# A change to a kernel

A Trainium2 kernel in raw Bass. Each change is traced through the code before it is run; then its result is given, and at the end why.

## The inputs

From the reference program:

~~~python
D_MODEL = 1024
BATCH = 1
SEQ = 1024
DEPTH = 1
CHUNK = 64
MEM_LEN = 256
W_A = D_MODEL
CONV_A = 3
W_B = D_MODEL
CONV_B = 31
W_X = D_MODEL
N_HEADS_X = 4
HEAD_DIM_X = W_X // N_HEADS_X
EPS = 1e-6
SPLIT_SIZES = (
    W_A, W_A, W_A, W_A,
    W_B, W_B, W_B,
    W_X, W_X,
    D_MODEL, D_MODEL, D_MODEL,
)
IN_COLS = sum(SPLIT_SIZES)
SPLIT_POINTS = tuple(int(v) for v in np.cumsum(SPLIT_SIZES)[:-1])
kernel_name = "hybrid_shortconv_conformer_memxattn_gated"
_drawn_inputs = setup_inputs
def setup_inputs(seed: int = 0) -> dict:
    key = jax.random.key(seed)
    ks = jax.random.split(key, 20)
    f32 = jnp.float32
    nrm = lambda k, shape: jax.random.normal(k, shape, f32)
    return {
        "x": nrm(ks[0], (BATCH, SEQ, D_MODEL)),
        "mem": nrm(ks[1], (BATCH, MEM_LEN, D_MODEL)),
        "norm_g": 1.0 + 0.02 * nrm(ks[2], (DEPTH, D_MODEL)),
        "w_in": nrm(ks[3], (DEPTH, D_MODEL, IN_COLS)) * D_MODEL ** -0.5,
        "conv_a_w": nrm(ks[4], (DEPTH, CONV_A, W_A)) * CONV_A ** -0.5,
        "w_out_a": nrm(ks[5], (DEPTH, W_A, D_MODEL)) * W_A ** -0.5,
        "conv_b_w": nrm(ks[6], (DEPTH, CONV_B, W_B)) * CONV_B ** -0.5,
        "conv_b_b": 0.02 * nrm(ks[7], (DEPTH, W_B)),
        "ln_b_g": 1.0 + 0.02 * nrm(ks[8], (DEPTH, W_B)),
        "ln_b_b": 0.02 * nrm(ks[9], (DEPTH, W_B)),
        "w_out_b": nrm(ks[10], (DEPTH, W_B, D_MODEL)) * W_B ** -0.5,
        "mem_norm_g": 1.0 + 0.02 * nrm(ks[11], (DEPTH, D_MODEL)),
        "w_kv": nrm(ks[12], (DEPTH, D_MODEL, 2 * W_X)) * D_MODEL ** -0.5,
        "w_out_x": nrm(ks[13], (DEPTH, W_X, D_MODEL)) * W_X ** -0.5,
        "w_o": nrm(ks[14], (DEPTH, D_MODEL, D_MODEL)) * D_MODEL ** -0.5,
        "final_g": 1.0 + 0.02 * nrm(ks[15], (D_MODEL,)),
    }
def setup_inputs(seed=0):
    import zlib
    import numpy as np
    out = dict(_drawn_inputs(seed))
    spreads = {}
    factors = {'norm_g': 4.085,
     'conv_b_b': 63.696,
     'ln_b_g': 64.0,
     'ln_b_b': 64.0,
     'mem_norm_g': 34.741,
     'final_g': 8.187}
    for name, (base, spread) in spreads.items():
        noise = np.random.default_rng([zlib.crc32(name.encode()), seed]).standard_normal(out[name].shape)
        drawn = base * np.exp(spread * noise) if base else spread * noise
        out[name] = __import__('jax').numpy.asarray(drawn.astype(out[name].dtype))
    for name, factor in factors.items():
        out[name] = (out[name] * factor).astype(out[name].dtype)
    return out
~~~

## The kernel

This version passes the check below. Parts that the changes do not touch are left out, as marked.

~~~python
import numpy as np
import concourse.bass as bass
from concourse import mybir
P = 128
D = 1024
S = 1024
MEM = 256
KB = D // P
SB = S // P
MB = MEM // P
HALF = 512
HEADS = 4
HEAD_DIM = D // HEADS
TAPS_A = 3
TAPS_B = 31
PAD_A = TAPS_A - 1
PAD_B = TAPS_B - 1
EPS = 1e-6
SCALE = float(HEAD_DIM) ** -0.5
COL_B_A, COL_C_A, COL_X_A, COL_Z_A, COL_VAL_B, COL_GATE_B, COL_Z_B, COL_Q, COL_Z_X, COL_G_A, COL_G_B, COL_G_X = range(12)
Q_B_IN = 0
Q_A_IN = Q_B_IN + KB
Q_A_OUT = Q_A_IN + 2 * KB
Q_B_Z = Q_A_OUT + KB
Q_B_OUT = Q_B_Z + KB // 2
# ... lines 26 to 30 left out
PC_CONV_A = 256
# ... lines 32 to 35 left out
PC_MEM_G = PC_LN_B + KB
PC_END = PC_MEM_G + KB
# ... lines 38 to 44 left out
def build(nc, x, mem, norm_g, w_in, conv_a_w, w_out_a, conv_b_w, conv_b_b, ln_b_g, ln_b_b, w_out_b,
# ... lines 46 to 48 left out
    with ctx:
        place = [(nc.sbuf_base + 31) // 32 * 32]
        def sbuf(name, shape, dtype, at=None):
# ... lines 52 to 57 left out
        u_hi = sbuf("u_hi", [P, KB, S], F32R)
        u_lo = sbuf("u_lo", [P, KB, S], F32R)
# ... lines 60 to 65 left out
        side = sbuf("side", [P, 2, S + 4], F32)
        shared = place[0]
        glu = sbuf("glu", [P, KB, PAD_B + S], F32)
# ... lines 69 to 76 left out
        spare = sbuf("spare", [P, S], F32)
        ident = sbuf("ident", [P, P], F32)
        ones = sbuf("ones", [P, P], F32)
        param = sbuf("param", [P, PC_END], F32)
        eps = sbuf("eps", [P, 1], F32)
        stat = sbuf("stat", [P, 48], F32)
        sumsq = stat[:, 0:8]
        rootms = stat[:, 8:16]
        rstd = stat[:, 16:24]
# ... lines 86 to 91 left out
        def psum(name):
            return ctx.enter_context(nc.psum_tensor(name, [P, S], F32))
        pair = [psum("pair0"), psum("pair1")]
        misc = ctx.enter_context(nc.psum_tensor("misc", [P, 4, HALF], F32))
        score = misc[:, :, :].rearrange("p b (s m) -> p (b s) m", m=MEM)
# ... lines 97 to 103 stand in the diff
            return [sem(name + "0"), sem(name + "1")]
        raw_loaded = sem2("raw_loaded")
        hi_done = sem2("hi_done")
        lo_done = sem2("lo_done")
        step_done = sem2("step_done")
        x_loaded = [sem(f"x_loaded{b}") for b in range(SB)]
        param_loaded = sem("param_loaded")
        const_done = sem("const_done")
        fills = sem("fills")
        param_turned = sem("param_turned")
        param_copied = sem("param_copied")
        sq_done = sem("sq_done")
        sq_odd_done = sem("sq_odd_done")
        root_done = sem("root_done")
        rstd_done = sem("rstd_done")
        x_scaled = sem("x_scaled")
        x_turned = sem("x_turned")
        u_hi_done = sem("u_hi_done")
        u_lo_done = sem("u_lo_done")
# ... lines 123 to 135 left out
        z_b_done = sem2("z_b_done")
# ... lines 137 to 143 left out
        b_a_done = sem("b_a_done")
        z_a_done = sem("z_a_done")
        y_a_product = sem("y_a_product")
        y_a_hi = sem("y_a_hi")
# ... lines 148 to 154 stand in the diff
        mem_rstd = sem("mem_rstd")
        mem_scaled = sem("mem_scaled")
        mem_turned = sem("mem_turned")
        mem_hi_done = sem("mem_hi_done")
# ... lines 159 to 176 left out
        pt_lo_done = sem("pt_lo_done")
        pv_done = sem("pv_done")
        y_x_product = sem("y_x_product")
        y_x_hi = sem("y_x_hi")
# ... lines 181 to 194 stand in the diff
        out_sq = sem("out_sq")
        out_root = sem("out_root")
        out_rstd = sem("out_rstd")
        out_ready = sem2("out_ready")
        out_stored = sem2("out_stored")
        w_in_t = w_in[0].rearrange("(k p) (g e) -> p k g e", p=P, e=P)
        w_kv_t = w_kv[0].rearrange("(k p) (g e) -> p k g e", p=P, e=P)
        w_out_t = {n: w[0].rearrange("(k p) (g e) -> p k g e", p=P, e=P)
                   for n, w in (("a", w_out_a), ("b", w_out_b), ("x", w_out_x))}
        w_o_rows = w_o[0].rearrange("(k p) e -> k p e", p=P)
# ... lines 205 to 207 left out
        def wait(engine, semaphore, count):
            if not (isinstance(count, int) and count == 0):
                engine.wait_ge(semaphore, count)
# ... lines 211 to 218 left out
        def _(sp):
            def load(slot, count, source):
                wait(sp, lo_done[slot], count)
                sp.dma_start(raw[:, slot, :].rearrange("p (k e) -> p k e", e=P), source).then_inc(raw_loaded[slot], 16)
# ... lines 223 to 234 stand in the diff
                load(0, Q_A_IN + c * 2, w_in_t[:, :, COL_C_A * KB + c, :])
                load(1, Q_A_IN + c * 2, w_in_t[:, :, COL_X_A * KB + c, :])
                load(0, Q_A_IN + c * 2 + 1, w_in_t[:, :, COL_B_A * KB + c, :])
                load(1, Q_A_IN + c * 2 + 1, w_in_t[:, :, COL_Z_A * KB + c, :])
            with sp.Fori(0, KB) as d:
                load(0, Q_A_OUT + d, w_in_t[:, :, COL_G_A * KB + d, :])
                load(1, Q_A_OUT + d, w_out_t["a"][:, :, d, :])
# ... lines 242 to 256 stand in the diff
                load(1, q, w_in_t[:, :, COL_Q * KB + h * 2, :])
                load(0, q + 1, w_kv_t[:, :, h * 2 + 1, :])
                load(1, q + 1, w_in_t[:, :, COL_Q * KB + h * 2 + 1, :])
                load(0, q + 2, w_kv_t[:, :, KB + h * 2, :])
                load(1, q + 2, w_in_t[:, :, COL_Z_X * KB + h * 2, :])
                load(0, q + 3, w_kv_t[:, :, KB + h * 2 + 1, :])
                load(1, q + 3, w_in_t[:, :, COL_Z_X * KB + h * 2 + 1, :])
            with sp.Fori(0, KB // 2) as i:
                load(0, Q_G_X + i, w_in_t[:, :, COL_G_X * KB + i * 2, :])
                load(1, Q_G_X + i, w_in_t[:, :, COL_G_X * KB + i * 2 + 1, :])
            sp.wait_ge(y_x_lo, 2 * HEADS)
            sp.wait_ge(prob_turned, HEADS)
            def x_out(i):
                for s in range(2):
# ... lines 271 to 283 stand in the diff
                        sp.wait_ge(lo_done[s], Q_FINAL)
                    wait(sp, out_ready[s], i)
                    sp.dma_start(raw[:, s, :], x_blocks[i * 2 + s]).then_inc(xres_loaded[s], 16)
            peeled(sp, SB // 2, residual)
            for s in range(2):
                sp.wait_ge(out_stored[s], 16 * (SB // 2))
# ... lines 290 to 294 left out
                                    pattern=[[-1, P]], channel_multiplier=1).then_inc(const_done, 1)
        @block.scalar
        def _(act):
            def w_round(slot, count):
# ... lines 299 to 344 stand in the diff
            def b_in(c):
                w_round(0, Q_B_IN + c + 1)
                wait(act, glu_done, c)
                act.activation(tile[:, 0, :], pair[0][:], ACT.Sigmoid).then_inc(gate_b_done, 1)
                w_round(1, Q_B_IN + c + 1)
            peeled(act, KB, b_in)
            act.wait_ge(conv_taps, 2 * TAPS_B)
            act.wait_ge(glu_done, KB)
            def a_in(c):
                q = Q_A_IN + c * 2
                w_round(0, q + 1)
                wait(act, y_a_product, c)
                act.activation(tile[:, 0, :], pair[0][:], ACT.Copy).then_inc(c_a_copied, 1)
                w_round(1, q + 1)
                w_round(0, q + 2)
                w_round(1, q + 2)
                wait(act, y_a_lo, c)
                act.activation(tile[:, 1, :], pair[1][:], ACT.Silu).then_inc(z_a_done, 1)
                act.wait_ge(y_a_product, c + 1)
                act.activation(y_hi[:, c, :], tile[:, 1, :], ACT.Copy).then_inc(y_a_hi, 1)
# ... lines 365 to 376 stand in the diff
                for s in range(2):
                    gate_out("a", Q_A_OUT, i, s)
                    for c in LN_AT[i * 2 + s]:
                        act.wait_ge(ln_centered, c + 1)
                        wait(act, ln_sqsum, c)
                        act.activation(misc2[:, 1, :], glu[:, c, PAD_B:], ACT.Square).then_inc(ln_squared, 1)
            act.wait_ge(var_done, 1)
            act.activation(side[:, 0, 0:S], misc2[:, 0, :], ACT.Sqrt, bias=eps[:, 0:1]).then_inc(ln_root, 1)
            act.wait_ge(stored["a"][0], 64)
            act.wait_ge(stored["a"][1], 64)
            def z_b(i, s):
                c = i * 2 + s
                act.wait_ge(step_done[s], Q_B_Z + i + 1)
                if s == 0:
                    wait(act, y_b_lo, i * 2)
                act.activation(tile[:, s, :], pair[s][:], ACT.Silu).then_inc(z_b_done[s], 1)
                act.wait_ge(ln_scaled, c + 1)
                act.activation(glu[:, c, PAD_B:], glu[:, c, PAD_B:], ACT.Silu,
                               scale=param[:, bass.ds(c + PC_LN_G, 1)],
                               bias=param[:, bass.ds(c + PC_LN_B, 1)]).then_inc(ln_swished, 1)
                act.wait_ge(y_b_product, c + 1)
                act.activation(y_hi[:, c, :], tile[:, s, :], ACT.Copy).then_inc(y_b_hi, 1)
# ... lines 399 to 407 left out
            for b in range(MB):
                act.wait_ge(mem_loaded[b], 16)
                act.activation(misc2[:, b, :], side[:, b, 0:D], ACT.Square,
                               accum_out=sumsq[:, b:b + 1]).then_inc(mem_sq, 1)
            act.wait_ge(mem_sq, MB)
            act.activation(rootms[:, 0:MB], sumsq[:, 0:MB], ACT.Sqrt, scale=1.0 / D,
                           bias=eps[:, 0:1]).then_inc(mem_root, 1)
# ... lines 415 to 427 left out
            def y_round(h):
                act.wait_ge(y_x_product, h * 2 + 2)
                for j in range(2):
                    act.activation(y_hi[:, h * 2 + j, :], tile[:, j, :], ACT.Copy).then_inc(y_x_hi, 1)
            def head(h):
                q = Q_ATT + h * 4
                def k_round(j):
                    w_round(0, q + j + 1)
                    act.activation(k_hi[:, j, :], pair[0][:, 0:MEM], ACT.Copy).then_inc(k_hi_done, 1)
                def q_round(j):
                    w_round(1, q + j + 1)
                    act.activation(y_hi[:, KB - 2 + j, :], pair[1][:], ACT.Copy).then_inc(q_hi_done, 1)
                def v_copy(j):
                    w_round(0, q + j + 3)
                    act.activation(v_turned[:], pair[0][:, 0:MEM], ACT.Copy).then_inc(v_copied, 1)
                def v_round(j):
                    act.wait_ge(v_turned_back, h * 2 + j + 1)
                    act.activation(v_hi[:, :, j * P:(j + 1) * P],
                                   pair[0][:, HALF:HALF + MEM].rearrange("p (b f) -> p b f", b=2),
                                   ACT.Copy).then_inc(v_hi_done, 1)
                def z_x(j):
                    w_round(1, q + j + 3)
                    wait(act, y_x_lo, h * 2)
                    act.activation(tile[:, j, :], pair[1][:], ACT.Silu).then_inc(z_x_done, 1)
# ... lines 452 to 465 left out
                for b in range(MB):
                    act.wait_ge(prob_turned, h + 1)
                    act.activation(y_hi[:, h * 2 + b, :], misc2[:, b, :], ACT.Copy).then_inc(pt_hi_done, 1)
                v_round(1)
                z_x(1)
            peeled(act, HEADS, head)
            y_round(HEADS - 1)
            with act.Fori(0, KB // 2) as i:
# ... lines 474 to 489 stand in the diff
            act.wait_ge(step_done[0], Q_FINAL)
            act.wait_ge(merged_done[0], KB // 2)
            act.wait_ge(merged_done[1], KB // 2 - 1)
            merged_round(0, 0, slice(0, KB - 1), [early_hi])
            act.wait_ge(merged_done[1], KB // 2)
# ... lines 495 to 497 left out
            def finish(i, s):
                b = i * 2 + s
                act.wait_ge(resid_done[s], i + 1)
                act.activation(misc2[:, s, :], raw[:, s, :], ACT.Square,
                               accum_out=sumsq[:, bass.ds(b, 1)]).then_inc(out_sq, 1)
                act.wait_ge(out_sq, b + 1)
                act.activation(rootms[:, bass.ds(b, 1)], sumsq[:, bass.ds(b, 1)], ACT.Sqrt, scale=1.0 / D,
                               bias=eps[:, 0:1]).then_inc(out_root, 1)
                act.wait_ge(out_ready[s], i + 1)
# ... lines 507 to 512 left out
            for s in range(2):
                finish(SB // 2 - 1, s)
        @block.vector
        def _(dve):
            def w_rest(slot, count):
                dve.wait_ge(hi_done[slot], count + 1)
                dve.tensor_tensor(w_lo[:, slot, :], raw[:, slot, :], w_hi[:, slot, :].bitcast(F32),
                                  ALU.subtract).then_inc(lo_done[slot], 1)
            dve.memset(eps[:], EPS).then_inc(fills, 1)
# ... lines 522 to 544 stand in the diff
                dve.scalar_tensor_tensor(out=u_lo[:, k, half(g)], in0=misc[:, n % 4, :],
                                         scalar=param[:, PC_NORM_G + k:PC_NORM_G + k + 1],
# ... lines 547 to 565 stand in the diff
                if source is not None:
                    dve.scalar_tensor_tensor(out=sums, in0=source, scalar=weight, in1=sums, op0=ALU.mult,
                                             op1=ALU.add).then_inc(counted, 1)
                elif tap == 0:
                    dve.tensor_scalar(sums, glu[:, c, 0:S], weight, param[:, bass.ds(c + PC_CONV_BIAS, 1)],
                                      ALU.mult, ALU.add).then_inc(counted, 1)
                elif tap < TAPS_B - 1:
                    dve.scalar_tensor_tensor(out=sums, in0=glu[:, c, tap:tap + S], scalar=weight, in1=sums,
                                             op0=ALU.mult, op1=ALU.add).then_inc(counted, 1)
                else:
                    dve.scalar_tensor_tensor(out=glu[:, c, PAD_B:], in0=glu[:, c, PAD_B:], scalar=weight,
                                             in1=sums, op0=ALU.mult, op1=ALU.add).then_inc(counted, 1)
# ... lines 578 to 581 left out
            def two_convs_at(c, first, n, sums, done):
                for t in range(n):
                    for s in range(2):
                        conv_tap(c + s, first + t, sums[s], done + (2 * t + s),
                                 source=glu[:, c + s, bass.ds(first + t, S)])
            def b_in(c, taps=lambda part: None):
# ... lines 588 to 591 left out
                dve.wait_ge(step_done[1], c + (Q_B_IN + 1))
                dve.tensor_tensor(glu[:, c, PAD_B:], pair[1][:], tile[:, 0, :], ALU.mult).then_inc(glu_done, 1)
# ... lines 594 to 606 left out
            def a_in(i):
                for s in range(2):
# ... lines 609 to 626 left out
                    wait(dve, conv_a_done, c * TAPS_A)
                    dve.tensor_tensor(side[:, 1, PAD_A:PAD_A + S], pair[1][:], tile[:, 0, :],
                                      ALU.mult).then_inc(cx_done, 1)
                    dve.wait_ge(cx_done, c + 1)
                    for tap in range(TAPS_A):
                        weight = param[:, bass.ds(c + (PC_CONV_A + tap * KB), 1)]
                        wait(dve, conv_a_done, c * TAPS_A + tap)
                        if tap == 0:
                            dve.tensor_scalar(tile[:, 0, :], side[:, 1, 0:S], weight, None,
                                              ALU.mult).then_inc(conv_a_done, 1)
                        else:
                            dve.scalar_tensor_tensor(out=tile[:, 0, :], in0=side[:, 1, tap:tap + S],
                                                     scalar=weight, in1=tile[:, 0, :], op0=ALU.mult,
                                                     op1=ALU.add).then_inc(conv_a_done, 1)
# ... lines 641 to 643 left out
                    dve.wait_ge(conv_a_done, c * TAPS_A + TAPS_A)
                    dve.tensor_tensor(tile[:, 0, :], pair[0][:], tile[:, 0, :], ALU.mult).then_inc(b_a_done, 1)
# ... lines 646 to 649 left out
                    dve.tensor_tensor(tile[:, 1, :], tile[:, 1, :], tile[:, 0, :], ALU.mult).then_inc(y_a_product, 1)
                    taps(3)
                    dve.wait_ge(y_a_hi, c + 1)
                    dve.tensor_tensor(y_lo[:, c, :], tile[:, 1, :], y_hi[:, c, :].bitcast(F32),
                                      ALU.subtract).then_inc(y_a_lo, 1)
            peeled(dve, KB // 2, a_in, last=True)
            def gate_out(branch, q, d, s, taps=lambda part: None):
                w_rest(0, d + (q + 1))
                taps(0)
                w_rest(1, d + (q + 1))
                dve.wait_ge(step_done[1], d + (q + 1))
# ... lines 661 to 666 stand in the diff
                    conv_tap(KB - 1, tap, side[:, 0, 0:S], taps_before + tap)
            def add_square(c):
                dve.wait_ge(ln_squared, c + 1)
                if c == 0:
                    dve.tensor_copy(side[:, 1, 0:S], misc2[:, 1, :]).then_inc(ln_sqsum, 1)
                else:
                    dve.wait_ge(ln_sqsum, c)
                    dve.tensor_tensor(side[:, 1, 0:S], misc2[:, 1, :], side[:, 1, 0:S], ALU.add).then_inc(ln_sqsum, 1)
            for d in range(KB):
                gate_out("a", Q_A_OUT, d, d % 2,
                         lambda part: last_conv(range(11 * d + 6 * part, min(11 * d + 6 + 5 * part, TAPS_B))))
                if d == 3:
                    dve.wait_ge(conv_taps, (KB - 1) * TAPS_B)
                    dve.wait_ge(conv6_taps, TAPS_B)
                    dve.tensor_tensor(side[:, 0, 0:S], glu[:, 0, PAD_B:], glu[:, 1, PAD_B:],
                                      ALU.add).then_inc(ln_sum, 1)
                    for c in range(2, KB):
                        dve.wait_ge(ln_sum, c - 1)
                        dve.tensor_tensor(side[:, 0, 0:S], side[:, 0, 0:S], glu[:, c, PAD_B:],
                                          ALU.add).then_inc(ln_sum, 1)
                if LN_AT[d]:
                    dve.wait_ge(mean_done, 1)
                for c in LN_AT[d]:
                    dve.tensor_tensor(glu[:, c, PAD_B:], misc2[:, 0, :], glu[:, c, PAD_B:],
                                      ALU.subtract).then_inc(ln_centered, 1)
# ... lines 692 to 695 left out
            dve.reciprocal(side[:, 1, 0:S], side[:, 0, 0:S]).then_inc(ln_rstd, 1)
            dve.wait_ge(ln_rstd, 1)
            def ln_scale(c):
                dve.scalar_tensor_tensor(out=glu[:, c, PAD_B:], in0=glu[:, c, PAD_B:], scalar=-1.0,
                                         in1=side[:, 1, 0:S], op0=ALU.mult, op1=ALU.mult).then_inc(ln_scaled, 1)
            def z_b(c, i, s, last=False):
                dve.wait_ge(z_b_done[s], i + 1)
                dve.wait_ge(ln_swished, c + 1)
                dve.tensor_tensor(tile[:, s, :], tile[:, s, :], glu[:, c, PAD_B:], ALU.mult).then_inc(y_b_product, 1)
# ... lines 705 to 748 left out
            def head(h):
# ... lines 750 to 756 left out
                def q_rest(j):
                    w_rest(1, q + j + 1)
                    dve.wait_ge(q_hi_done, h * 2 + j + 1)
                    dve.tensor_tensor(y_lo[:, KB - 2 + j, :], pair[1][:], y_hi[:, KB - 2 + j, :].bitcast(F32),
                                      ALU.subtract).then_inc(q_lo_done, 1)
                def v_rest(j):
                    dve.wait_ge(v_hi_done, h * 2 + j + 1)
                    dve.tensor_tensor(v_lo[:, :, j * P:(j + 1) * P],
                                      pair[0][:, HALF:HALF + MEM].rearrange("p (b f) -> p b f", b=2),
                                      v_hi[:, :, j * P:(j + 1) * P].bitcast(F32),
                                      ALU.subtract).then_inc(v_lo_done, 1)
# ... lines 768 to 779 left out
                dve.tensor_scalar(negpeak, peak, -SCALE, None, ALU.mult).then_inc(negpeak_done, 1)
# ... lines 781 to 783 left out
                dve.wait_ge(exp_done, h * SB + SB)
                dve.reciprocal(rstd[:, 0:SB], rowsum).then_inc(denom_done, 1)
                dve.wait_ge(denom_done, h + 1)
                for b in range(SB):
                    dve.tensor_scalar(prob[:, b // 4, b % 4, :], prob[:, b // 4, b % 4, :], rstd[:, b:b + 1],
                                      None, ALU.mult).then_inc(prob_done, 1)
                w_rest(1, q + 3)
                w_rest(0, q + 4)
                for b in range(MB):
                    dve.wait_ge(pt_hi_done, h * MB + b + 1)
                    dve.tensor_tensor(y_lo[:, h * 2 + b, :], misc2[:, b, :], y_hi[:, h * 2 + b, :].bitcast(F32),
                                      ALU.subtract).then_inc(pt_lo_done, 1)
                v_rest(1)
                w_rest(1, q + 4)
            peeled(dve, HEADS, head)
            for j in range(2):
                y_product(HEADS - 1, j)
            y_rest(HEADS - 1)
# ... lines 802 to 826 stand in the diff
                dve.wait_ge(hi[s], i + (Q_FINAL + 1) if count is None else count)
                dve.tensor_tensor(w_lo[:, s, :].rearrange("p (k e) -> p k e", e=P)[:, k, :],
                                  merged[:, k, bass.ds((i * 2 + s) * P, P)],
# ... lines 830 to 837 stand in the diff
            merged_rest(0, 0, slice(KB - 1, KB))
            merged_rest(0, 1)
            def finish(i, s):
                b = i * 2 + s
                dve.wait_ge(xres_loaded[s], i * 16 + 16)
                dve.wait_ge(step_done[s], i + (Q_FINAL + 1))
                dve.tensor_tensor(raw[:, s, :], pair[s][:], raw[:, s, :], ALU.add).then_inc(resid_done[s], 1)
                dve.wait_ge(out_root, b + 1)
                dve.reciprocal(rstd[:, bass.ds(b, 1)], rootms[:, bass.ds(b, 1)]).then_inc(out_rstd, 1)
                dve.wait_ge(out_rstd, b + 1)
# ... lines 848 to 854 stand in the diff
                        merged_rest(i + 1, s)
                    finish(i, s)
            peeled(dve, SB // 2, finish_pair, last=True)
        @block.tensor
        def _(pe):
            def block_product(slot, k, operand_hi, operand_lo, halves=(0, 1)):
                at = slice(k * P, (k + 1) * P)
                first, final = k == 0, k == KB - 1
                for weight, operand, opens, closes in ((w_hi, operand_hi, first, False),
                                                       (w_hi, operand_lo, False, False),
                                                       (w_lo, operand_hi, False, final)):
                    for b in halves:
                        last = pe.matmul(pair[slot][:, half(b)], weight[:, slot, at], operand[:, k, half(b)],
                                         start=opens, stop=closes)
                return last
            def step(slot, count, operand_hi, operand_lo):
                pe.wait_ge(lo_done[slot], count + 1)
                for k in range(KB):
                    last = block_product(slot, k, operand_hi, operand_lo)
                last.then_inc(step_done[slot], 1)
            pe.wait_ge(const_done, 2)
            pe.wait_ge(param_loaded, 16 * 8)
            for at, n in ((0, P), (P, TAPS_B * KB - P), (2 * P, PC_END - PC_CONV_A)):
                pe.transpose(pair[0][:, at:at + n], spare[0:n, at:at + P], ident[0:n, 0:n]).then_inc(param_turned, 1)
            def turn_x(g, k):
                n = g * KB + k
                if n >= 4:
                    pe.wait_ge(u_lo_done, n - 3)
                for j in range(4):
                    turned = pe.transpose(misc[:, n % 4, j * P:(j + 1) * P],
                                          glu[:, 4 * g + j, PAD_B + k * P:PAD_B + (k + 1) * P], ident[:])
                turned.then_inc(x_turned, 1)
            def half_step(slot, b):
                for k in range(KB):
                    last = block_product(slot, k, u_hi, u_lo, halves=(b,))
# ... lines 890 to 908 stand in the diff
            with pe.Fori(1, KB) as c:
                pe.wait_ge(gate_b_done, c)
                step(0, c + Q_B_IN, u_hi, u_lo)
                pe.wait_ge(glu_done, c)
                step(1, c + Q_B_IN, u_hi, u_lo)
            pe.wait_ge(gate_b_done, KB)
            def a_in(c):
                q = c * 2 + Q_A_IN
                wait(pe, b_a_done, c)
                step(0, q, u_hi, u_lo)
                if isinstance(c, int):
                    pe.wait_ge(glu_done, KB)
                wait(pe, z_a_done, c)
# ... lines 922 to 927 left out
            def gate_out(branch, q, d):
                wait(pe, gate_done[branch], d)
                step(0, d + q, u_hi, u_lo)
                if isinstance(d, int) and d == 0:
                    pe.wait_ge(z_a_done if branch == "a" else z_b_done[1], KB if branch == "a" else KB // 2)
                    pe.wait_ge(y_a_lo if branch == "a" else y_b_lo, KB)
                wait(pe, gated[branch], d)
                step(1, d + q, y_hi, y_lo)
# ... lines 936 to 939 left out
            def mean_of(source, target):
                for b in range(2):
                    last = pe.matmul(target[:, half(b)], ones[:], source[:, half(b)], start=True, stop=True)
                return last
            pe.wait_ge(fills, 4)
            pe.wait_ge(ln_sum, KB - 1)
# ... lines 946 to 955 stand in the diff
                for s in range(2):
                    pe.wait_ge(z_b_done[s], i)
                    step(s, i + Q_B_Z, u_hi, u_lo)
            pe.wait_ge(z_b_done[0], KB // 2)
            gate_out("b", Q_B_OUT, 0)
            with pe.Fori(1, 4) as d:
                gate_out("b", Q_B_OUT, d)
            pe.wait_ge(mem_scaled, MB)
            for k in range(KB):
                for b in range(MB):
                    turned = pe.transpose(score[:, k, b * P:(b + 1) * P], side[:, b, k * P:(k + 1) * P], ident[:])
# ... lines 967 to 969 left out
            pe.wait_ge(gate_done["b"], KB)
# ... lines 971 to 984 left out
            def head(h):
                q = h * 4 + Q_ATT
                first_head = isinstance(h, int) and h == 0
                def mem_step(j):
                    pe.wait_ge(lo_done[0], q + j + 1)
                    for k in range(KB):
                        at = slice(k * P, (k + 1) * P)
# ... lines 992 to 1021 left out
                for b in range(SB):
                    if b == SB // 2:
                        wait(pe, y_x_product, h * 2)
# ... lines 1025 to 1035 left out
                pe.wait_ge(prob_done, h * SB + SB)
# ... lines 1037 to 1047 left out
            def gate_x(i):
                for s in range(2):
                    if isinstance(i, int):
                        pe.wait_ge(v_lo_done if s == 0 else z_x_done, 2 * HEADS)
                    wait(pe, gate_x_done[s], i)
                    step(s, i + Q_G_X, u_hi, u_lo)
            peeled(pe, KB // 2, gate_x)
            pe.wait_ge(y_x_lo, 2 * HEADS)
            def x_out(i):
                for s in range(2):
                    if isinstance(i, int):
                        pe.wait_ge(gate_x_done[s], KB // 2)
                    wait(pe, gated_x[s], i)
# ... lines 1061 to 1067 stand in the diff
                    pe.wait_ge(lo_done[0], Q_FINAL + 1)
                last = block_product(0, k, u_hi, u_lo)
            last.then_inc(step_done[0], 1)
            pe.wait_ge(gated_x[1], KB // 2)
            step(1, Q_FINAL, u_hi, u_lo)
            with pe.Fori(1, SB // 2) as i:
                for s in range(2):
                    pe.wait_ge(resid_done[s], i)
                    step(s, i + Q_FINAL, u_hi, u_lo)
_INS = ["x", "mem", "norm_g", "w_in", "conv_a_w", "w_out_a", "conv_b_w", "conv_b_b", "ln_b_g", "ln_b_b",
        "w_out_b", "mem_norm_g", "w_kv", "w_out_x", "w_o", "final_g"]
# ... lines 1079 to 1091 left out
~~~

## The check

Each version is built for the chip and then run in the instruction-level simulator with its race detector on. The run must end, and the outputs must be finite and agree with the reference within bounds. A version can fail by a data race, a semaphore race, a deadlock, NaN or inf, wrong values, a read of memory that it has not written, or a refusal by the build. The simulator fills memory that was never written with NaN and refuses most reads of bytes that still belong to an earlier tile.

## Change 1, to the kernel above

~~~diff
--- before.py
+++ after.py
@@ -97,7 +97,7 @@
         misc2 = misc[:, :, :].rearrange("p (a b) f -> p a (b f)", a=2)
         prob = side[:, :, 0:S].rearrange("p a (s m) -> p a s m", m=MEM)
         part_a = nc.dram_tensor("part_a", (KB, P, S), F32).ap()
-        part_b = nc.dram_tensor("part_b", (KB, P, S), F32).ap()
+        part_ab = nc.dram_tensor("part_ab", (KB, P, S), F32).ap()
         def sem(name):
             return ctx.enter_context(nc.semaphore(name))
         def sem2(name):
@@ -148,7 +148,9 @@
         y_a_lo = sem("y_a_lo")
         gate_done = {"a": sem("gate_a_done"), "b": sem("gate_b_out_done")}
         gated = {"a": sem("gated_a"), "b": sem("gated_b")}
-        stored = {"a": sem2("stored_a"), "b": sem2("stored_b")}
+        stored = {"a": sem2("stored_a"), "b": sem2("stored_ab")}
+        part_a_loaded = sem("part_a_loaded")
+        joined = sem("joined")
         mem_loaded = sem2("mem_loaded")
         mem_sq = sem("mem_sq")
         mem_root = sem("mem_root")
@@ -181,14 +183,13 @@
         y_x_lo = sem("y_x_lo")
         gate_x_done = sem2("gate_x_done")
         parts_loaded = sem2("parts_loaded")
-        parts_added = sem("parts_added")
         gated_x = sem2("gated_x")
         merged_done = sem2("merged_done")
-        wo_loaded = sem("wo_loaded")
+        wo_loaded = sem2("wo_loaded")
         early_hi = sem("early_hi")
         early_lo = sem("early_lo")
-        wo_hi_done = sem("wo_hi_done")
-        wo_lo_done = sem("wo_lo_done")
+        wo_hi_done = sem2("wo_hi_done")
+        wo_lo_done = sem2("wo_lo_done")
         xres_loaded = sem2("xres_loaded")
         fg_loaded = sem("fg_loaded")
         resid_done = sem2("resid_done")
@@ -223,12 +224,26 @@
             def b_in(c):
                 load(0, Q_B_IN + c, w_in_t[:, :, COL_GATE_B * KB + c, :])
                 load(1, Q_B_IN + c, w_in_t[:, :, COL_VAL_B * KB + c, :])
-            for b in range(SB):
+            def load_x(b):
                 sp.dma_start(glu[:, b, PAD_B:], x_blocks[b]).then_inc(x_loaded[b], 16)
-                if b == 3:
-                    load(0, Q_B_IN, w_in_t[:, :, COL_GATE_B * KB, :])
-                if b == 5:
-                    load(1, Q_B_IN, w_in_t[:, :, COL_VAL_B * KB, :])
+            for b in range(SB // 2):
+                load_x(b)
+            conv_b_rows = conv_b_w[0].rearrange("j (k c) -> (j k) c", c=P)
+            sp.dma_start(spare[:, 0:P], conv_b_rows[0:P]).then_inc(param_loaded, 16)
+            sp.dma_start(spare[0:TAPS_B * KB - P, P:2 * P], conv_b_rows[P:TAPS_B * KB]).then_inc(param_loaded, 16)
+            at = 0
+            for source, n in ((conv_a_w[0].rearrange("j (k c) -> (j k) c", c=P), TAPS_A * KB),
+                              (norm_g.rearrange("l (k c) -> (l k) c", c=P), KB),
+                              (conv_b_b.rearrange("l (k c) -> (l k) c", c=P), KB),
+                              (ln_b_g.rearrange("l (k c) -> (l k) c", c=P), KB),
+                              (ln_b_b.rearrange("l (k c) -> (l k) c", c=P), KB),
+                              (mem_norm_g.rearrange("l (k c) -> (l k) c", c=P), KB)):
+                sp.dma_start(spare[at:at + n, 2 * P:3 * P], source).then_inc(param_loaded, 16)
+                at += n
+            load(0, Q_B_IN, w_in_t[:, :, COL_GATE_B * KB, :])
+            for b in range(SB // 2, SB):
+                load_x(b)
+            load(1, Q_B_IN, w_in_t[:, :, COL_VAL_B * KB, :])
             with sp.Fori(1, KB) as c:
                 b_in(c)
             with sp.Fori(0, KB) as c:
@@ -242,15 +257,22 @@
             with sp.Fori(0, KB // 2) as i:
                 load(0, Q_B_Z + i, w_in_t[:, :, COL_Z_B * KB + i * 2, :])
                 load(1, Q_B_Z + i, w_in_t[:, :, COL_Z_B * KB + i * 2 + 1, :])
-            for d in range(2):
+            for s in range(2):
+                sp.wait_ge(stored["a"][s], 16 * (KB // 2))
+            def b_out(d):
                 load(0, Q_B_OUT + d, w_in_t[:, :, COL_G_B * KB + d, :])
                 load(1, Q_B_OUT + d, w_out_t["b"][:, :, d, :])
+                wait(sp, joined, d)
+                sp.dma_start(spare[:], part_a[d]).then_inc(part_a_loaded, 16)
+            for d in range(2):
+                b_out(d)
             for b in range(MB):
                 sp.wait_ge(ln_scaled, KB)
                 sp.dma_start(side[:, b, 0:D], mem_blocks[b]).then_inc(mem_loaded[b], 16)
             with sp.Fori(2, KB) as d:
-                load(0, Q_B_OUT + d, w_in_t[:, :, COL_G_B * KB + d, :])
-                load(1, Q_B_OUT + d, w_out_t["b"][:, :, d, :])
+                b_out(d)
+            sp.wait_ge(joined, KB)
+            sp.dma_start(spare[:], final_g.rearrange("(a d) -> a d", a=1).to_broadcast([P, D])).then_inc(fg_loaded, 16)
             with sp.Fori(0, HEADS) as h:
                 q = Q_ATT + h * 4
                 load(0, q, w_kv_t[:, :, h * 2, :])
@@ -271,13 +293,10 @@
                     d = i * 2 + s
                     load(s, i + Q_X_OUT, w_out_t["x"][:, :, d, :])
                     wait(sp, merged_done[s], i)
-                    sp.dma_start(tile[:, s, :], part_a[d]).then_inc(parts_loaded[s], 16)
-                    sp.dma_start(side[:, s, 0:S], part_b[d]).then_inc(parts_loaded[s], 16)
-                    wait(sp, wo_lo_done, d)
-                    sp.dma_start(spare[:], w_o_rows[d]).then_inc(wo_loaded, 16)
+                    sp.dma_start(tile[:, s, :], part_ab[d]).then_inc(parts_loaded[s], 16)
+                    wait(sp, wo_lo_done[s], i)
+                    sp.dma_start(side[:, s, 0:S], w_o_rows[d]).then_inc(wo_loaded[s], 16)
             peeled(sp, KB // 2, x_out)
-            sp.wait_ge(merged_done[0], KB // 2)
-            sp.dma_start(side[:, 0, 0:D], final_g.rearrange("(a d) -> a d", a=1).to_broadcast([P, D])).then_inc(fg_loaded, 16)
             def residual(i):
                 for s in range(2):
                     if isinstance(i, int):
@@ -299,46 +318,42 @@
                 act.wait_ge(raw_loaded[slot], count * 16 + 16)
                 wait(act, step_done[slot], count)
                 act.activation(w_hi[:, slot, :], raw[:, slot, :], ACT.Copy).then_inc(hi_done[slot], 1)
-            conv_b_rows = conv_b_w[0].rearrange("j (k c) -> (j k) c", c=P)
-            act.dma_start(spare[:, 0:P], conv_b_rows[0:P]).then_inc(param_loaded, 16)
-            act.dma_start(spare[0:TAPS_B * KB - P, P:2 * P], conv_b_rows[P:TAPS_B * KB]).then_inc(param_loaded, 16)
-            at = 0
-            for source, n in ((conv_a_w[0].rearrange("j (k c) -> (j k) c", c=P), TAPS_A * KB),
-                              (norm_g.rearrange("l (k c) -> (l k) c", c=P), KB),
-                              (conv_b_b.rearrange("l (k c) -> (l k) c", c=P), KB),
-                              (ln_b_g.rearrange("l (k c) -> (l k) c", c=P), KB),
-                              (ln_b_b.rearrange("l (k c) -> (l k) c", c=P), KB),
-                              (mem_norm_g.rearrange("l (k c) -> (l k) c", c=P), KB)):
-                act.dma_start(spare[at:at + n, 2 * P:3 * P], source).then_inc(param_loaded, 16)
-                at += n
             def square(b):
                 act.wait_ge(x_loaded[b], 16)
                 wait(act, sq_done, b // 2)
                 act.activation(tile[:, 0, :], glu[:, b, PAD_B:], ACT.Square,
                                accum_out=sumsq[:, b:b + 1]).then_inc(sq_done, 1)
-            def root(g):
-                act.wait_ge(sq_done, 2 * g + 2)
-                act.wait_ge(sq_odd_done, 2 * g + 2)
-                act.wait_ge(fills, 2)
-                act.activation(rootms[:, 4 * g:4 * g + 4], sumsq[:, 4 * g:4 * g + 4], ACT.Sqrt,
+            def root(b):
+                act.wait_ge(sq_done if b % 2 == 0 else sq_odd_done, b // 2 + 1)
+                act.activation(rootms[:, b:b + 1], sumsq[:, b:b + 1], ACT.Sqrt,
                                scale=1.0 / D, bias=eps[:, 0:1]).then_inc(root_done, 1)
             def u_round(g, k):
                 n = g * KB + k
                 act.wait_ge(x_turned, n + 1)
                 act.activation(u_hi[:, k, half(g)], misc[:, n % 4, :], ACT.Copy,
                                scale=param[:, PC_NORM_G + k:PC_NORM_G + k + 1]).then_inc(u_hi_done, 1)
+            act.wait_ge(fills, 1)
+            act.activation(rootms[:, 0:1], eps[:, 0:1], ACT.Sqrt).then_inc(root_done, 1)
             square(0)
+            act.wait_ge(root_done, 1)
+            root(0)
+            root(1)
             square(2)
-            root(0)
+            root(2)
+            root(3)
+            w_round(0, 0)
             act.wait_ge(param_copied, 2)
             for k in range(KB):
                 u_round(0, k)
                 if k == 2:
                     square(4)
+                    root(4)
+                if k == 4:
+                    root(5)
                 if k == 5:
-                    w_round(0, 0)
-            square(6)
-            root(1)
+                    square(6)
+                    root(6)
+            root(7)
             w_round(1, 0)
             for k in range(KB):
                 u_round(1, k)
@@ -365,12 +380,12 @@
             peeled(act, KB, a_in)
             def gate_out(branch, q, i, s):
                 d = i * 2 + s
-                part = part_a if branch == "a" else part_b
+                part = part_a if branch == "a" else part_ab
                 w_round(0, q + d + 1)
                 wait(act, stored[branch][s], i * 16)
                 act.activation(tile[:, s, :], pair[0][:], ACT.Sigmoid).then_inc(gate_done[branch], 1)
                 w_round(1, q + d + 1)
-                act.wait_ge(gated[branch], d + 1)
+                act.wait_ge(gated["a"] if branch == "a" else joined, d + 1)
                 act.dma_start(part[d], tile[:, s, :]).then_inc(stored[branch][s], 16)
             act.wait_ge(y_a_lo, KB)
             for i in range(KB // 2):
@@ -474,16 +489,16 @@
                 for s in range(2):
                     w_round(s, i + (Q_G_X + 1))
                     act.activation(merged[:, i * 2 + s, :], pair[s][:], ACT.Sigmoid).then_inc(gate_x_done[s], 1)
-            def wo_round(d):
-                act.wait_ge(wo_loaded, d * 16 + 16)
+            def wo_round(i, s):
+                act.wait_ge(wo_loaded[s], i * 16 + 16)
                 act.wait_ge(step_done[1], Q_X_OUT)
-                act.activation(u_hi[:, d, :], spare[:], ACT.Copy).then_inc(wo_hi_done, 1)
+                act.activation(u_hi[:, i * 2 + s, :], side[:, s, 0:S], ACT.Copy).then_inc(wo_hi_done[s], 1)
             with act.Fori(0, KB // 2 - 1) as i:
                 for s in range(2):
-                    wo_round(i * 2 + s)
+                    wo_round(i, s)
                     w_round(s, i + (Q_X_OUT + 1))
             for s in range(2):
-                wo_round(KB - 2 + s)
+                wo_round(KB // 2 - 1, s)
             def merged_round(i, s, k=slice(0, KB), done=hi_done):
                 act.activation(w_hi[:, s, :].rearrange("p (k e) -> p k e", e=P)[:, k, :],
                                merged[:, k, bass.ds((i * 2 + s) * P, P)], ACT.Copy).then_inc(done[s], 1)
@@ -522,23 +537,17 @@
             dve.memset(ones[:], 1.0 / D).then_inc(fills, 1)
             dve.memset(glu[:, :, 0:PAD_B], 0.0).then_inc(fills, 1)
             dve.memset(side[:, 1, 0:PAD_A], 0.0).then_inc(fills, 1)
-            dve.wait_ge(param_turned, 3)
-            dve.tensor_copy(param[:, 0:TAPS_B * KB], pair[0][:, 0:TAPS_B * KB]).then_inc(param_copied, 1)
-            dve.tensor_copy(param[:, PC_CONV_A:PC_END], pair[0][:, PC_CONV_A:PC_END]).then_inc(param_copied, 1)
-            dve.wait_ge(param_copied, 2)
-            dve.wait_ge(fills, 4)
             def square(b):
                 dve.wait_ge(x_loaded[b], 16)
                 wait(dve, sq_odd_done, b // 2)
                 dve.tensor_tensor_reduce(tile[:, 1, :], glu[:, b, PAD_B:], glu[:, b, PAD_B:], 1.0, 0.0,
                                          ALU.mult, ALU.add, sumsq[:, b:b + 1]).then_inc(sq_odd_done, 1)
-            def scale_x(g):
-                dve.wait_ge(root_done, g + 1)
-                dve.reciprocal(rstd[:, 4 * g:4 * g + 4], rootms[:, 4 * g:4 * g + 4]).then_inc(rstd_done, 1)
-                dve.wait_ge(rstd_done, g + 1)
-                for b in range(4 * g, 4 * g + 4):
-                    dve.tensor_scalar(glu[:, b, PAD_B:], glu[:, b, PAD_B:], rstd[:, b:b + 1], None,
-                                      ALU.mult).then_inc(x_scaled, 1)
+            def scale_x(b):
+                dve.wait_ge(root_done, b + 2)
+                dve.reciprocal(rstd[:, b:b + 1], rootms[:, b:b + 1]).then_inc(rstd_done, 1)
+                dve.wait_ge(rstd_done, b + 1)
+                dve.tensor_scalar(glu[:, b, PAD_B:], glu[:, b, PAD_B:], rstd[:, b:b + 1], None,
+                                  ALU.mult).then_inc(x_scaled, 1)
             def u_rest(g, k):
                 n = g * KB + k
                 dve.wait_ge(u_hi_done, n + 1)
@@ -547,19 +556,33 @@
                                          in1=u_hi[:, k, half(g)].bitcast(F32), op0=ALU.mult,
                                          op1=ALU.subtract).then_inc(u_lo_done, 1)
             square(1)
+            scale_x(0)
+            scale_x(1)
             square(3)
-            scale_x(0)
+            scale_x(2)
+            dve.wait_ge(param_turned, 3)
+            dve.tensor_copy(param[:, 0:TAPS_B * KB], pair[0][:, 0:TAPS_B * KB]).then_inc(param_copied, 1)
+            dve.tensor_copy(param[:, PC_CONV_A:PC_END], pair[0][:, PC_CONV_A:PC_END]).then_inc(param_copied, 1)
+            scale_x(3)
+            dve.wait_ge(param_copied, 2)
+            w_rest(0, 0)
             for k in range(KB):
                 u_rest(0, k)
                 if k == 2:
                     square(5)
+                if k == 3:
+                    scale_x(4)
+                if k == 4:
+                    scale_x(5)
+                if k == 5:
+                    square(7)
                 if k == 6:
-                    w_rest(0, 0)
-            square(7)
-            scale_x(1)
+                    scale_x(6)
+            scale_x(7)
             w_rest(1, 0)
             for k in range(KB):
                 u_rest(1, k)
+            dve.wait_ge(fills, 4)
             def conv_tap(c, tap, sums, done, source=None, counted=conv_taps):
                 wait(dve, counted, done)
                 weight = param[:, bass.ds(tap * KB + c + PC_CONV_B, 1)]
@@ -661,6 +684,10 @@
                 dve.wait_ge(gate_done[branch], d + 1)
                 dve.tensor_tensor(tile[:, s, :], pair[1][:], tile[:, s, :], ALU.mult).then_inc(gated[branch], 1)
                 taps(1)
+                if branch == "b":
+                    dve.wait_ge(gated[branch], d + 1)
+                    dve.wait_ge(part_a_loaded, d * 16 + 16)
+                    dve.tensor_tensor(tile[:, s, :], tile[:, s, :], spare[:], ALU.add).then_inc(joined, 1)
             taps_before = 6 * TAPS_B
             def last_conv(taps):
                 for tap in taps:
@@ -802,25 +829,22 @@
             with dve.Fori(0, KB // 2) as i:
                 for s in range(2):
                     w_rest(s, i + (Q_G_X + 1))
-            def wo_rest(d):
-                dve.wait_ge(wo_hi_done, d + 1)
-                dve.tensor_tensor(u_lo[:, d, :], spare[:], u_hi[:, d, :].bitcast(F32),
-                                  ALU.subtract).then_inc(wo_lo_done, 1)
+            def wo_rest(i, s):
+                d = i * 2 + s
+                dve.wait_ge(wo_hi_done[s], i + 1)
+                dve.tensor_tensor(u_lo[:, d, :], side[:, s, 0:S], u_hi[:, d, :].bitcast(F32),
+                                  ALU.subtract).then_inc(wo_lo_done[s], 1)
             def merge(i, s):
                 d = i * 2 + s
                 dve.wait_ge(gate_x_done[s], KB // 2)
                 dve.wait_ge(step_done[s], i + (Q_X_OUT + 1))
                 dve.tensor_tensor(merged[:, d, :], pair[s][:], merged[:, d, :], ALU.mult).then_inc(gated_x[s], 1)
-                dve.wait_ge(parts_added, d + 1)
+                dve.wait_ge(parts_loaded[s], i * 16 + 16)
                 dve.wait_ge(gated_x[s], i + 1)
                 dve.tensor_tensor(merged[:, d, :], merged[:, d, :], tile[:, s, :], ALU.add).then_inc(merged_done[s], 1)
-            def add_parts(i, s):
-                dve.wait_ge(parts_loaded[s], i * 32 + 32)
-                dve.tensor_tensor(tile[:, s, :], tile[:, s, :], side[:, s, 0:S], ALU.add).then_inc(parts_added, 1)
             with dve.Fori(0, KB // 2 - 1) as i:
                 for s in range(2):
-                    wo_rest(i * 2 + s)
-                    add_parts(i, s)
+                    wo_rest(i, s)
                     w_rest(s, i + (Q_X_OUT + 1))
                     merge(i, s)
             def merged_rest(i, s, k=slice(0, KB), hi=hi_done, count=None, lo=lo_done):
@@ -830,8 +854,7 @@
                                   w_hi[:, s, :].rearrange("p (k e) -> p k e", e=P)[:, k, :].bitcast(F32),
                                   ALU.subtract).then_inc(lo[s], 1)
             for s in range(2):
-                wo_rest(KB - 2 + s)
-                add_parts(KB // 2 - 1, s)
+                wo_rest(KB // 2 - 1, s)
                 if s == 1:
                     merged_rest(0, 0, slice(0, KB - 1), [early_hi], 1, [early_lo])
                 merge(KB // 2 - 1, s)
@@ -848,7 +871,7 @@
                 dve.wait_ge(fg_loaded, 16)
                 wait(dve, out_stored[s], i * 16)
                 dve.scalar_tensor_tensor(out=tile[:, s, :], in0=raw[:, s, :], scalar=rstd[:, bass.ds(b, 1)],
-                                         in1=side[:, 0, 0:D], op0=ALU.mult, op1=ALU.mult).then_inc(out_ready[s], 1)
+                                         in1=spare[:], op0=ALU.mult, op1=ALU.mult).then_inc(out_ready[s], 1)
             def finish_pair(i):
                 for s in range(2):
                     if not (isinstance(i, int) and i == SB // 2 - 1):
@@ -890,19 +913,24 @@
                 if b == 1:
                     last.then_inc(step_done[slot], 1)
             pe.wait_ge(x_scaled, 4)
-            for k in range(KB):
+            ahead = 4
+            for k in range(ahead):
                 turn_x(0, k)
             pe.wait_ge(param_copied, 2)
-            pe.wait_ge(u_lo_done, KB)
             pe.wait_ge(lo_done[0], 1)
-            half_step(0, 0)
+            for k in range(KB):
+                pe.wait_ge(u_lo_done, k + 1)
+                block_product(0, k, u_hi, u_lo, halves=(0,))
+                if k + ahead < KB:
+                    turn_x(0, k + ahead)
             pe.wait_ge(x_scaled, 8)
-            for k in range(4):
+            for k in range(ahead):
                 turn_x(1, k)
             pe.wait_ge(lo_done[1], 1)
-            half_step(1, 0)
-            for k in range(4, KB):
-                turn_x(1, k)
+            for k in range(KB):
+                block_product(1, k, u_hi, u_lo, halves=(0,))
+                if k + ahead < KB:
+                    turn_x(1, k + ahead)
             pe.wait_ge(u_lo_done, 2 * KB)
             half_step(0, 1)
             half_step(1, 1)
@@ -946,10 +974,10 @@
             mean_of(side[:, 0, :], misc2[:, 0, :]).then_inc(mean_done, 1)
             with pe.Fori(5, KB) as d:
                 gate_out("a", Q_A_OUT, d)
+            pe.wait_ge(gate_done["a"], KB)
+            step(0, Q_B_Z, u_hi, u_lo)
             pe.wait_ge(ln_sqsum, KB)
             mean_of(side[:, 1, :], misc2[:, 0, :]).then_inc(var_done, 1)
-            pe.wait_ge(gate_done["a"], KB)
-            step(0, Q_B_Z, u_hi, u_lo)
             pe.wait_ge(gated["a"], KB)
             step(1, Q_B_Z, u_hi, u_lo)
             with pe.Fori(1, KB // 2) as i:
@@ -1061,7 +1089,8 @@
                     step(s, i + Q_X_OUT, y_hi, y_lo)
             peeled(pe, KB // 2, x_out)
             pe.wait_ge(gated_x[0], KB // 2)
-            pe.wait_ge(wo_lo_done, KB)
+            for s in range(2):
+                pe.wait_ge(wo_lo_done[s], KB // 2)
             pe.wait_ge(early_lo, 1)
             for k in range(KB):
                 if k == KB - 1:
~~~

### Trace

1. The hunks, in order.
 - DRAM `part_b` becomes `part_ab`.
 - Semaphores: new `part_a_loaded`, `joined`; `parts_added` goes; `wo_loaded`, `wo_hi_done`, `wo_lo_done` become pairs.
 - SP start: parameter loads into `spare` move from the scalar queue to SP, between x blocks 3 and 4.
 - SP branch b: waits on `stored["a"]`; `b_out(d)` loads `part_a[d]` into `spare`; then a wait `joined` >= KB and `final_g` into `spare`, before the head loads.
 - SP `x_out`: `part_ab` to `tile`, `w_o` rows to `side`.
 - Scalar: per-block `root`, a first Sqrt on `eps`, new order; `gate_out` waits on `joined` for b; `wo_round(i, s)` reads `side`.
 - Vector: per-block `scale_x`, later `param` copies, `joined` add, `wo_rest(i, s)`, `finish` reads `spare`.
 - PE: interleaved turns and products, var step after `step(0, Q_B_Z)`, paired waits on `wo_lo_done`.

2. Start, root counts. The first Sqrt waits `fills` 1, which is the vector engine's `eps` memset, and makes `root_done` 1. `root(b)` makes it b + 2, and `scale_x(b)` waits for `b + 2`. Is the write of `rootms[:, 0:1]` ordered against `root(0)`? `act.wait_ge(root_done, 1)` stands between them. `root(1)` waits `sq_odd_done` 1, `root(5)` waits 3, which is `square(5)` at vector k == 2. `root(7)` waits 4, from `square(7)` at k == 5, which itself follows `scale_x(5)` and so `root(5)` at scalar k == 4. No cycle there.

3. Could the parameter path stall at the start? SP issues eight loads of 16 and PE waits `16 * 8`. PE transposes into `pair[0]`, and the vector engine copies after `param_turned` 3. `w_round(0, 0)` on the scalar engine needs only SP's slot 0 load. PE waits `x_scaled` 4, and `scale_x(3)` comes after the copies, which need only PE's earlier transposes. The order holds.

4. PE interleave. `turn_x(0, 4)` is n = 4 into bank 0 and waits `u_lo_done` 1, which follows the scalar read through `u_hi_done`. `block_product(0, k)` waits `u_lo_done` k + 1 and `lo_done[0]` 1. For the second group, `turn_x(1, 3)` is n = 11 and waits 8, so the first half of u is whole before the slot 1 products. `turn_x(1, 4)` waits 9, from `u_rest(1, 0)`, which needs `x_turned` 9 issued already by `turn_x(1, 0)`. That closes. `pair[0]` is written only after `param_copied` 2.

5. The moved `pe.wait_ge(gate_done["a"], KB)` and `step(0, Q_B_Z, ...)` write `pair[0]` only after the eighth sigmoid has read it. Its weights come from `w_rest(0, Q_A_OUT + 8)` in the last a gate, which does not wait on `var_done`. Fine.

6. `part_a` read back. `sp.wait_ge(stored["a"][s], 16 * (KB // 2))` is 64 for each slot, all four stores. The Z_B loads stand before this wait on SP, so the last a gate, which needs load Q_B_Z in both slots, is not held. `spare` for load d, from d = 1 on, is guarded by `wait(sp, joined, d)`, and the add waits `part_a_loaded` d * 16 + 16 with only one load in flight.

7. Does `b_out` feed the weight pipeline soon enough? Scalar `gate_out` for gate d does `w_round(0, q + d + 1)` before its sigmoid, so gate d needs the slot 0 load of number Q_B_OUT + d + 1. The vector `gate_out` needs `w_rest(0, d + (q + 1))` and `w_rest(1, d + (q + 1))` before its product.
 - Gate 0 needs loads Q_B_OUT + 1. SP at d = 1 issues both before `wait(sp, joined, 1)`. Met.
 - Gate 3 needs loads Q_B_OUT + 4. SP reaches them after `joined` 3, that is after gates 0 to 2, and issues them before `wait(sp, joined, 4)`. Met.
 - Gate 6 needs loads Q_B_OUT + 7, in `b_out(7)` ahead of its wait for `joined` 7. Met.
 - Gate 7 needs loads Q_B_OUT + 8.

8. Where is load Q_B_OUT + 8 issued? `b_out(7)` was the last of branch b, so it is the first head load, `load(0, q, w_kv_t[:, :, h * 2, :])` with q = Q_ATT. The definition of Q_ATT is left out, but load counts run one per slot: the raw buffer's semaphore rises by 16 per load, and after `b_out(7)` slot 0 has had Q_B_OUT + 8 loads, `raw_loaded[0]` = 16 * (Q_B_OUT + 8). The heads' `w_round(0, q + j + 1)` starts at q + 1 for j = 0, so number q is rounded by gate 7, as expected.

9. The new SP lines come between: `sp.wait_ge(joined, KB)`, then `final_g`, then the head loop. SP waits for `joined` 8. `joined` is incremented only in the vector `gate_out` for b, once per gate, so its eighth increment belongs to gate 7.
 - Scalar gate 7 waits `raw_loaded[0]` >= (Q_B_OUT + 8) * 16 + 16. The value is 16 lower and the next load is behind SP's wait. Its Sigmoid, and so `gate_done["b"]` 8, never comes.
 - Vector gate 7 waits at `w_rest(0, ...)` for `hi_done[0]` Q_B_OUT + 9, which that `w_round` would give. So `joined` stays at 7.
 - SP stands at 8.

10. Does anything escape the cycle? `gate_out` on the scalar engine takes no last-trip argument and always calls `w_round(0, q + d + 1)`; its b call sites are among lines left out, but the function body is printed. No other printed line loads `raw` for this number, since only SP's `load` increments `raw_loaded`. In the version before, the head loads followed `b_out`'s loop directly with no wait on gate results, which is why it ran.

11. Remaining places. `x_out` loads `side[:, s]` after `prob_turned` HEADS and each refill after `wo_lo_done[s]` i; the scalar read comes before through `wo_hi_done`. `tile[:, s]` refills after `merged_done[s]` i. `finish` reads `spare` after `fg_loaded` 16. These look ordered, though never reached.

12. Weighing: the start and the joins hold, but the three-way cycle SP (`joined` 8), scalar (`raw_loaded[0]`), vector (`hi_done[0]`) is certain on every schedule. Nothing before it was found to fail, so the forecast is a deadlock at the last branch b gate.

Verdict before the run: it deadlocks (chance of passing: 3 in 100).

### Result

The version deadlocked.

~~~text
DeadlockException: Deadlock detected!
simulate(): machine quiescent with 7 timeline(s) still parked — deadlock:
  Core 0: ACT waits for SP, SP waits for DVE, DVE waits for ACT.
  The program has branches, so an instruction said to be still to come may never run.
  Core 0: ACT is stuck at I-925 (EventSemaphore, just before kernel.py:320): raw_loaded0 (Sem100) is 704 and must be >= 720. SP I-274 (DMACopy, kernel.py:223) would add 16, but comes 5 instructions after I-257, where SP is stuck; 6 more instructions would add to it.
  Core 0: SP is stuck at I-257 (DMACopy, kernel.py:275): joined (Sem165) is 7 and must be >= 8. DVE I-3059 (TensorTensor, kernel.py:690) adds 1 on each pass of its loop, and DVE is stuck in that loop at I-3063; 1 more instruction would add to it.
  Core 0: DVE is stuck at I-3063 (TensorTensor, kernel.py:534): hi_done0 (Sem102) is 44 and must be >= 45. ACT I-902 (Activation, kernel.py:320) adds 1 on each pass of its loop, and ACT is stuck in that loop at I-925; 13 more instructions would add to it.
  Core 0: PL is stuck at I-6589 (EventSemaphore, just after kernel.py:313): barrier_Pool_Activation_PE_DVE_SP_gather (Sem96) is 0 and must be >= 4. ACT I-6580 (Drain, just after kernel.py:522) would add 1, but comes 178 instructions after I-925, where ACT is stuck; 3 more instructions would add to it.
  Core 0: PE is stuck at I-5072 (EventSemaphore, just before kernel.py:1020): gate_b_out_done (Sem157) is 7 and must be >= 8. ACT I-906 (Activation, kernel.py:386) adds 1 on each pass of its loop, and ACT is stuck in that loop at I-925; 1 more instruction would add to it.
~~~

## Trying a fix

Steps 7 to 9 found this fault. `raw_loaded0` 704 is 44 loads, with Q_B_OUT + 8 = 44; ACT wants 720, SP wants `joined` 8 at 7, DVE wants `hi_done0` 45 at 44. The `final_g` wait must follow the head loads, since gate 7 consumes the first one.

~~~diff
--- before.py
+++ after.py
@@ -272,6 +272,4 @@
             with sp.Fori(2, KB) as d:
                 b_out(d)
-            sp.wait_ge(joined, KB)
-            sp.dma_start(spare[:], final_g.rearrange("(a d) -> a d", a=1).to_broadcast([P, D])).then_inc(fg_loaded, 16)
             with sp.Fori(0, HEADS) as h:
                 q = Q_ATT + h * 4
@@ -284,4 +282,6 @@
                 load(0, q + 3, w_kv_t[:, :, KB + h * 2 + 1, :])
                 load(1, q + 3, w_in_t[:, :, COL_Z_X * KB + h * 2 + 1, :])
+            sp.wait_ge(joined, KB)
+            sp.dma_start(spare[:], final_g.rearrange("(a d) -> a d", a=1).to_broadcast([P, D])).then_inc(fg_loaded, 16)
             with sp.Fori(0, KB // 2) as i:
                 load(0, Q_G_X + i, w_in_t[:, :, COL_G_X * KB + i * 2, :])
~~~

The first head loads of both slots now leave SP with no wait on `joined`, so gate 7 can round its weights and raise `joined` to 8. The kept wait still guards `spare` against the last add. No count or allocation changes. The risk is a second fault in the heads, in `x_out` with its paired counts, or at the end, none of which the failing run completed; the printed waits there close, so passing is likely. Chance of passing: 88 in 100.

The patched version passed the check.

The pass confirms that the waiting cycle is gone and that the later phases run; the patched version was not run on a chip. The patch cures the fault. It only moves the `final_g` copy behind the head loads, still ahead of its place before the change; placing both lines after the gate_x loads would also do. In the cause, "must follow the head loads" is too strong: only the first load of each slot has to precede the wait. In the forecast, "no wait on `joined`" is false: `wait(sp, joined, d)` with d = 7 still precedes them.

## Why change 1 failed

The deciding rule comes from the code: each gate prefetches the next step's weights in both slots before its product, so the last branch b gate needs loads that SP issues after branch b. Before the change, the head loads followed branch b with no wait on a gate's result. On a chip the same waits would hang: the Trainium skill's page on hangs names unsatisfiable waits as a cause (not run).

The trace in hindsight. Steps 7 to 9 decided it and hold.

Step 4 is false in "`pair[0]` is written only after `param_copied` 2": the parameter transposes, `pe.transpose(pair[0][:, at:at + n], ...)`, write it earlier; the statement holds for the products. That has no bearing on the result.

Step 8 noted that the definition of Q_ATT is left out, but the load count does not depend on it. The failing run reached the last b gate, so the start-up order in steps 2 to 4 did not block it, and the patched version keeps that order. The places that step 11 called ordered though never reached were reached by the patched version, which passed.

To carry over. When a wait is added to a load queue, count which later load each earlier stage prefetches. A wait for the stage's last result must come after the loads that this last stage itself needs.
